# A change to a kernel

A Trainium2 kernel in Tile for eight cores. Each change is traced through the code before it is run; then its result is given, and at the end why.

## The inputs

From the reference program:

~~~python
D_MODEL = 2048
BATCH = 1
SEQ = 256
DEPTH = 1
SSM_EXPAND = 2
D_INNER = SSM_EXPAND * D_MODEL
SSM_HEAD_DIM = 64
SSM_HEADS = D_INNER // SSM_HEAD_DIM
SSM_GROUPS = 8
SSM_HEADS_PER_GROUP = SSM_HEADS // SSM_GROUPS
SSM_STATE = 128
SSM_CONV = 4
SSM_CHUNK = 256
D_XBC = D_INNER + 2 * SSM_GROUPS * SSM_STATE
ATTN_HEAD_DIM = 128
ATTN_HEADS = D_MODEL // ATTN_HEAD_DIM
D_ATTN = ATTN_HEADS * ATTN_HEAD_DIM
MOBA_BLOCK = 256
MOBA_TOPK = 3
MOBA_QCHUNK = 32
REL_BUCKETS = 32
REL_MAX_DIST = 128
D_FF = 5632
FFN_CONV = 3
EPS = 1e-6
IN_SPLITS = (D_INNER, D_XBC, SSM_HEADS, D_ATTN, D_ATTN, D_ATTN, 2 * D_MODEL)
D_IN_PROJ = sum(IN_SPLITS)
kernel_name = "hybrid_ssd_moba_convffn"
_drawn_inputs = setup_float32
def setup_float32(seed: int = 0) -> dict:
    key = jax.random.key(0)
    ks = jax.random.split(key, 24)
    f32 = jnp.float32
    def nrm(k, shape, scale):
        return jax.random.normal(k, shape, f32) * scale
    dt0 = jnp.exp(jax.random.uniform(ks[5], (DEPTH, SSM_HEADS), f32, math.log(1e-3), math.log(1e-1)))
    return {
        "x": nrm(ks[0], (BATCH, SEQ, D_MODEL), 1.0),
        "attn_norm_w": 1.0 + nrm(ks[1], (DEPTH, D_MODEL), 0.02),
        "w_in": nrm(ks[2], (DEPTH, D_MODEL, D_IN_PROJ), D_MODEL ** -0.5),
        "b_gate": nrm(ks[3], (DEPTH, 2 * D_MODEL), 0.02),
        "ssm_conv_w": nrm(ks[4], (DEPTH, SSM_CONV, D_XBC), SSM_CONV ** -0.5),
        "ssm_conv_b": nrm(ks[6], (DEPTH, D_XBC), 0.02),
        "ssm_dt_bias": dt0 + jnp.log(-jnp.expm1(-dt0)),
        "ssm_a_log": jnp.log(jax.random.uniform(ks[7], (DEPTH, SSM_HEADS), f32, 1.0, 16.0)),
        "ssm_d": 1.0 + nrm(ks[8], (DEPTH, SSM_HEADS), 0.1),
        "ssm_norm_w": 1.0 + nrm(ks[9], (DEPTH, D_INNER), 0.02),
        "q_norm_w": 1.0 + nrm(ks[10], (DEPTH, ATTN_HEAD_DIM), 0.02),
        "k_norm_w": 1.0 + nrm(ks[11], (DEPTH, ATTN_HEAD_DIM), 0.02),
        "rel_bias": nrm(ks[12], (REL_BUCKETS, ATTN_HEADS), 0.5),
        "w_ssm_out": nrm(ks[13], (DEPTH, D_INNER, D_MODEL), D_INNER ** -0.5),
        "w_attn_out": nrm(ks[14], (DEPTH, D_ATTN, D_MODEL), D_ATTN ** -0.5),
        "w_out": nrm(ks[15], (DEPTH, D_MODEL, D_MODEL), D_MODEL ** -0.5),
        "ffn_norm_w": 1.0 + nrm(ks[16], (DEPTH, D_MODEL), 0.02),
        "w_up": nrm(ks[17], (DEPTH, D_MODEL, 2 * D_FF), D_MODEL ** -0.5),
        "ffn_conv_w": nrm(ks[18], (DEPTH, FFN_CONV, 2 * D_FF), FFN_CONV ** -0.5),
        "ffn_conv_b": nrm(ks[19], (DEPTH, 2 * D_FF), 0.02),
        "w_down": nrm(ks[20], (DEPTH, D_FF, D_MODEL), D_FF ** -0.5),
    }
def setup_float32(seed=0):
    import zlib
    import numpy as np
    out = dict(_drawn_inputs(seed))
    spreads = {}
    factors = {'attn_norm_w': 3.18,
     'b_gate': 8.0,
     'ssm_conv_b': 3.889,
     'ssm_norm_w': 5.463,
     'q_norm_w': 8.0,
     'k_norm_w': 8.0,
     'ffn_norm_w': 4.356,
     'ffn_conv_b': 4.303,
     'ssm_d': 42.442}
    for name, (base, spread) in spreads.items():
        noise = np.random.default_rng([zlib.crc32(name.encode()), seed]).standard_normal(out[name].shape)
        drawn = base * np.exp(spread * noise) if base else spread * noise
        out[name] = __import__('jax').numpy.asarray(drawn.astype(out[name].dtype))
    for name, factor in factors.items():
        out[name] = (out[name] * factor).astype(out[name].dtype)
    return out
def setup_inputs():
    return {k: jnp.asarray(v).astype(jnp.bfloat16) for k, v in setup_float32(0).items()}
~~~

## The kernel

This version passes the check below. Parts that the changes do not touch are left out, as marked.

~~~python
import math
import ml_dtypes
import numpy as np
import concourse.bass as bass
from concourse import mybir
AX = ("core_a", "core_b", "hbm")
F32 = mybir.dt.float32
BF = mybir.dt.bfloat16
ACT = mybir.ActivationFunctionType
ALU = mybir.AluOpType
D = 2048
S = 256
KT = 16
NEG = -1e30
EPS = 1e-6
OFF_Z, OFF_X = 0, 4096
OFF_B, OFF_C = 8192, 9216
OFF_DT = 10240
OFF_Q = 10304
OFF_K, OFF_V = OFF_Q + 2048, OFF_Q + 4096
OFF_G = OFF_Q + 6144
GROUPS = [list(range(8))]
# ... lines 23 to 35 left out
def _bucket(dist):
    n = np.maximum(dist, 0)
    nf = np.maximum(n, 1).astype(np.float32)
    large = 16 + (np.log(nf / np.float32(16)) / np.float32(math.log(8)) * np.float32(16)).astype(np.int32)
    large = np.minimum(large, 31)
    return np.where(n < 16, n, large)
def _consts():
# ... lines 43 to 50 left out
    for h in range(8):
        for part in range(3):
            big[part * 8 + h, h * 128:(h + 1) * 128] = 1.0
    dist = 255 - np.arange(384)
    bk = _bucket(dist)
    for j in range(384):
        big[bk[j] if dist[j] >= 0 else 32, 1024 + j] = 1.0
    return bf.astype(ml_dtypes.bfloat16), big.astype(ml_dtypes.bfloat16)
def kernel(tc, ins, outs):
    nc = tc.nc
    V, A, P, T, SY = nc.vector, nc.scalar, nc.gpsimd, nc.tensor, nc.sync
# ... lines 62 to 66 left out
    def cols(w, off, n, stride):
        return w[0][:, bass.ds(ps_ * stride + off, n)].rearrange("(k p) n -> p k n", p=128)
    from contextlib import ExitStack
    with ExitStack() as root:
        root.enter_context(tc.manual_schedule(engines={mybir.EngineType.PE, mybir.EngineType.Activation, mybir.EngineType.DVE, mybir.EngineType.Pool, mybir.EngineType.SP}))
        const = root.enter_context(tc.tile_pool(name="const", bufs=1))
        wts = root.enter_context(tc.tile_pool(name="wts", bufs=1))
        exch = root.enter_context(tc.tile_pool(name="exch", bufs=1))
        keep = root.enter_context(tc.tile_pool(name="keep", bufs=1))
        dram = root.enter_context(tc.tile_pool(name="dram", bufs=1, space=bass.MemoryType.DRAM))
        pmm = root.enter_context(tc.tile_pool(name="pmm", bufs=4, space=bass.MemoryType.PSUM))
        paux = root.enter_context(tc.tile_pool(name="paux", bufs=4, space=bass.MemoryType.PSUM))
        def mm_ps(name):
            return pmm.tile([128, 512], F32, tag="mm", name=name)
        def aux_ps(name, dt=F32):
            return paux.tile([128, 512 if dt == F32 else 1024], dt, tag="aux", name=name)
        ph1 = ExitStack()
        p1 = ph1.enter_context(tc.tile_pool(name="p1", bufs=1))
        p0 = ph1.enter_context(tc.tile_pool(name="p0", bufs=1))
        wz = p1.tile([128, 256], BF, name="wz")
        V.memset(wz[:], 0.0)
        pw = paux.tile([128, 512], F32, tag="aux", name="ps_warm")
        for _ in range(14):
            T.matmul(pw[:, 0:256], lhsT=wz[:, 0:128], rhs=wz[:], start=True, stop=True)
        dum = p1.tile([128, 1], BF, name="dum")
        chain = []
        def after(inst, dep, why):
            tc.add_manual_dep(inst.ins, dep.ins.name, mybir.DependencyInfo(mybir.DependencyClass.Sync, mybir.DependencyReason.DATA), reason=why)
        def wdma(dst, src, depth=3):
            d = SY.dma_start(out=dst, in_=src)
            if len(chain) >= depth:
                after(d, chain[-depth], "bounded weight prefetch depth")
            chain.append(d)
            return d
        cbf = const.tile([128, 512], BF, name="cbf")
        ident, triu, ones, tmask = cbf[:, 0:128], cbf[:, 128:256], cbf[:, 256:384], cbf[:, 128:512]
        x = p0.tile([128, 2, D], BF, name="x", offset=0)
        xin = ins["x"][0].rearrange("(t p) n -> p t n", p=128)
        v1 = const.tile([16, 128], BF, name="v1")
# ... lines 106 to 113 left out
        va = const.tile([6, 5, 128], BF, name="va")
        dtb = const.tile([128, 2, 8], BF, name="dtb")
        cw = ins["ssm_conv_w"][0]
        cb_ = ins["ssm_conv_b"][0]
        vc = const.tile([8, 128], BF, name="vc")
        qkb = const.tile([128, 2, 128], BF, name="qkb")
        tab = const.tile([64, 2], BF, name="tab")
        cbig = const.tile([128, 1408], BF, name="cbig")
        P.memset(cbig[32:64, 0:1024], 0.0)
        P.memset(cbig[64:128, 0:1024], 0.0)
        dcol = const.tile([128, 4], BF, name="dcol")
        sel, oh = cbig[:, 0:1024], cbig[0:64, 1024:1408]
        vg = const.tile([6, 128], BF, name="vg")
        xsl = p1.tile([128, 2, 256], BF, name="xsl")
        vb = const.tile([11, 4, 128], BF, name="vb")
# ... lines 129 to 164 left out
        def sdma(n):
            with nc.allow_non_contiguous_dma(reason="few tiny vectors"):
                for _ in range(min(n, len(smalls_))):
                    d, sr = smalls_.pop(0)
                    SY.dma_start(out=d, in_=sr)
        w_in = ins["w_in"]
        def wt(off, shape, name, dt=BF):
            return wts.tile(shape, dt, name=name, offset=off)
        w_dt = const.tile([128, KT, 8], BF, name="w_dt")
# ... lines 174 to 178 left out
        w_k = wt(49152, [128, KT, 256], "w_k")
        w_v = wt(57344, [128, KT, 256], "w_v")
        w_g = wt(65536, [128, 2, KT, 256], "w_g")
        for q in range(4):
            if q == 0:
                for i in range(2):
                    SY.dma_start(out=w_xs[:, 2 * i:2 * i + 2, :], in_=cols(w_in, OFF_X, 512, 512)[:, 2 * i:2 * i + 2, :])
            else:
                wdma(w_xs[:, 4 * q:4 * q + 4, :], cols(w_in, OFF_X, 512, 512)[:, 4 * q:4 * q + 4, :])
            if q == 1:
# ... lines 189 to 200 left out
        wdma(w_c[:], cols(w_in, OFF_C, 128, 128))
        for w_, off in ((w_q, OFF_Q), (w_k, OFF_K), (w_v, OFF_V)):
            for q in range(2):
                wdma(w_[:, 8 * q:8 * q + 8, :], cols(w_in, off, 256, 256)[:, 8 * q:8 * q + 8, :])
# ... lines 205 to 209 left out
        xpad = p1.tile([128, 2, 4, 256], BF, name="xpad")
        onec = const.tile([128, 1], F32, name="onec")
        V.memset(onec[:], 1.0)
        mhalf = const.tile([128, 1], F32, name="mhalf")
        V.memset(mhalf[:], -0.5)
        spl = p1.tile([128, 2, 128], BF, name="spl")
        P.memset(spl[:], 0.0)
        P.memset(xpad[:], 0.0)
        def rsqrt(dst, src, n):
            P.tensor_tensor(dst, src, mhalf[:].to_broadcast([128, n]), ALU.pow)
        def hilo(dst, src):
            V.tensor_copy(dst[:, 0, :], src)
            V.tensor_tensor(dst[:, 1, :], src, dst[:, 0, :], ALU.subtract)
        def bcast(ps, hl, i):
            for part in range(2):
                T.matmul(ps, lhsT=hl[:, part, i:i + 1].to_broadcast([128, 128]), rhs=ident, start=(part == 0), stop=(part == 1))
        anw = const.tile([128, 16], F32, name="anw")
        ssq = p1.tile([128, 2, 2], F32, name="ssq")
        rx = p1.tile([128, 2], F32, name="rx")
        junk = p0.tile([128, 2, 1024], BF, name="junk", offset=8192)
        hT = p1.tile([128, KT, S], BF, name="hT")
        def x_T(g):
            pt = aux_ps(f"ps_xT{g}", BF)
            pt = pt[:, 0:512].rearrange("p (k n) -> p k n", k=2)
            for t in range(2):
                for j in range(2):
                    T.transpose(pt[:, j, t * 128:(t + 1) * 128], x[:, t, (2 * g + j) * 128:(2 * g + j + 1) * 128], ident)
            if g == 0:
                ps1 = aux_ps("ps_v1", BF)
                T.transpose(ps1[:, 0:16], v1[:], ident[0:16, 0:16])
                V.tensor_copy(anw[:], ps1[:, 0:16])
            for j in range(2):
                k = 2 * g + j
                if g % 2 == 1:
                    A.activation(hT[:, k, :], pt[:, j, :], ACT.Copy, scale=anw[:, k:k + 1])
                else:
                    V.tensor_scalar(hT[:, k, :], pt[:, j, :], anw[:, k:k + 1], None, ALU.mult)
        pxs = [mm_ps(f"ps_xs{j}") for j in range(4)]
        def xs_part(k0, k1):
            for j in range(4):
                for k in range(k0, k1):
                    T.matmul(pxs[j][:, 0:S], lhsT=w_xs[:, k, j * 128:(j + 1) * 128], rhs=hT[:, k, :], start=(k == 0), stop=(k == KT - 1))
        def xs_quarter(q):
            xs_part(4 * q, 4 * q + 4)
# ... lines 254 to 270 left out
        rbx = p1.tile([128, S], F32, name="rbx")
        rxh = p1.tile([128, 2, 2], BF, name="rxh")
        hilo(rxh, rx[:])
        e1s = exch.tile([128, 8, 4, S], BF, name="e1s", offset=0)
        e1a = exch.tile([128, 8, 2, S], BF, name="e1a", offset=16384)
        ctx1 = tc.collective(replica_groups=GROUPS, shared_outs=[e1s[:], e1a[:]], sems=2)
        cc = ctx1.__enter__()
        xsT = p1.tile([128, 4, S], BF, name="xsT")
        bcT = p1.tile([128, 2, S], BF, name="bcT")
        vav = const.tile([128, 40], F32, name="vav")
        cvw = lambda k, j: vav[:, 8 * k + j:8 * k + j + 1]
        cvb = lambda j: vav[:, 32 + j:33 + j]
        def proj(w, ps):
            for k in range(KT):
                T.matmul(ps, lhsT=w(k), rhs=hT[:, k, :], start=(k == 0), stop=(k == KT - 1))
        def conv_a(ps):
            u0 = p1.tile([128, S], F32, tag="u0", name="u0", bufs=4)
            V.tensor_tensor(u0[:], ps, rbx[:], ALU.mult)
            return u0
        def conv_b(j, u0):
            acc = p1.tile([128, S], F32, tag="acc", name="acc", bufs=4)
            A.activation(acc[:], u0[:], ACT.Identity, bias=cvb(j), scale=cvw(3, j))
            return acc
        def conv_c(j, u0, acc):
            for sh in (1, 2, 3):
                V.scalar_tensor_tensor(acc[:, sh:S], u0[:, 0:S - sh], cvw(3 - sh, j), acc[:, sh:S], ALU.mult, ALU.add)
# ... lines 297 to 303 left out
        for k in range(5):
            T.transpose(pva[:, 8 * k:8 * k + 6], va[:, k, :], ident[0:6, 0:6])
        V.tensor_copy(vav[:].rearrange("p (k j) -> p k j", k=5)[:, :, 0:6], pva[:, 0:40].rearrange("p (k j) -> p k j", k=5)[:, :, 0:6])
        pdt = aux_ps("ps_dt")
# ... lines 308 to 310 left out
        def conv_pair(js, us, accs, shs=(1, 2, 3)):
            for sh in shs:
                for j, u0, acc in zip(js, us, accs):
                    V.scalar_tensor_tensor(acc[:, sh:S], u0[:, 0:S - sh], cvw(3 - sh, j), acc[:, sh:S], ALU.mult, ALU.add)
        u = [None] * 6
        ac = [None] * 6
        dtr = p1.tile([128, 2, 8], F32, name="dtr")
        dt = p1.tile([128, 2, 8], F32, name="dt")
        dte = p1.tile([128, 2, 8], F32, name="dte")
        dtA = p1.tile([128, 2, 8], F32, name="dtA")
        aneg = p1.tile([128, 8], F32, name="aneg")
# ... lines 322 to 335 left out
        rx2 = p1.tile([128, 2], F32, name="rx2")
        acs = p1.tile([128, 2, 8], F32, name="acs")
        nacs = p1.tile([128, 2, 8], F32, name="nacs")
        res = p1.tile([128, 2, 8], F32, name="res")
        dtp = p1.tile([128, 2, 24], BF, name="dtp")
        def split3(dst, src):
            P.tensor_copy(dst[:, :, 0:8], src[:])
            P.tensor_tensor(res[:], src[:], dst[:, :, 0:8], ALU.subtract)
            P.tensor_copy(dst[:, :, 8:16], res[:])
            P.tensor_tensor(res[:], res[:], dst[:, :, 8:16], ALU.subtract)
            P.tensor_copy(dst[:, :, 16:24], res[:])
        tabb = const.tile([64, 2, 128], BF, name="tabb")
# ... lines 348 to 350 left out
        def small_acs():
            pac = aux_ps("ps_acs")
            T.matmul(pac[:, 0:24], lhsT=triu, rhs=dtp[:, 0, :], start=True, stop=True)
            T.matmul(pac[:, 24:48], lhsT=ones, rhs=dtp[:, 0, :], start=True, stop=False)
            T.matmul(pac[:, 24:48], lhsT=triu, rhs=dtp[:, 1, :], start=False, stop=True)
            V.tensor_reduce(acs[:], pac[:, 0:48].rearrange("p (t a h) -> p t h a", t=2, a=3), mybir.AxisListType.X, ALU.add)
            P.tensor_scalar(nacs[:], acs[:], -1.0, None, ALU.mult)
            split3(spl, acs)
        splT = p1.tile([128, S], BF, name="splT")
        def small_spl():
            psp = aux_ps("ps_spl", BF)
            for t in range(2):
                T.transpose(psp[:, 128 * t:128 * t + 128], spl[:, t, :], ident)
            V.tensor_copy(splT[:], psp[:, 0:S])
        def small_x(t):
            pxx = aux_ps(f"ps_X{t}", BF)
            for j in range(4):
                T.transpose(pxx[:, j * 128:(j + 1) * 128], xsT[:, j, t * 128:(t + 1) * 128], ident)
            for j in range(4):
                dst = xpad[:, t, j, :].rearrange("p (q e) -> p q e", q=4)[:, 0::3, :]
                src = pxx[:, j * 128:(j + 1) * 128].rearrange("p (q e) -> p q e", q=2)
                V.tensor_tensor(dst, src, dt[:, t, 2 * j:2 * j + 2].unsqueeze(2).to_broadcast([128, 2, 64]), ALU.mult)
        cbt = p1.tile([128, 384], BF, name="cbt")
        def small_cb():
            pcb = aux_ps("ps_cb")
            T.matmul(pcb[:, 0:256], lhsT=bcT[:, 0, 0:128], rhs=bcT[:, 1, :], start=True, stop=True)
            T.matmul(pcb[:, 256:384], lhsT=bcT[:, 0, 128:256], rhs=bcT[:, 1, 128:256], start=True, stop=True)
            V.tensor_tensor(cbt[:], pcb[:, 0:384], tmask, ALU.mult)
        tz = p1.tile([128, 2, 384], BF, name="tz")
        tzd = dram.tile([2, 128 * 384], BF, name="tzd")
        bt = p1.tile([128, 2, 256], BF, name="bt")
        nrw = const.tile([128, 8], F32, name="nrw")
        dcf = const.tile([128, 4], F32, name="dcf")
        wbc = const.tile([128, 2, 128], F32, name="wbc")
        nrmw = lambda j: nrw[:, j:j + 1]
        def small_tz():
            for h in range(2):
                ptz = aux_ps(f"ps_tz{h}")
                T.matmul(ptz[:, 0:384], lhsT=tabb[:, h, :], rhs=oh, start=True, stop=True)
                A.activation(tz[:, h, :], ptz[:, 0:384], ACT.Copy)
        def tz_dma():
            for h in range(2):
                P.dma_start(out=tzd[h].rearrange("(p n) -> p n", p=128), in_=tz[:, h, :])
            for h in range(2):
                P.dma_start(out=bt[:, h, :], in_=tzd[h, 127:127 + 128 * 383].rearrange("(p r) -> p r", r=383)[:, 0:256])
        def small_vc():
            pvc = aux_ps("ps_vc", BF)
            T.transpose(pvc[:, 0:4], vc[0:4, :], ident[0:4, 0:4])
            V.tensor_copy(nrw[:, 0:4], pvc[:, 0:4])
            V.tensor_copy(dcf[:], dcol[:])
            V.tensor_scalar(wbc[:, 0, :], qkb[:, 0, :], 128.0 ** -0.5, None, ALU.mult)
            V.tensor_copy(wbc[:, 1, :], qkb[:, 1, :])
        yz = p0.tile([128, 4, S], F32, name="yz", offset=6144)
        ex = p0.tile([128, 8, 384], BF, name="ex", offset=0)
        mx = p0.tile([128, 8, 384], BF, name="mx", offset=10240)
        def decay(h):
            pa = aux_ps(f"ps_al{h}")
            T.matmul(pa[:, 0:256], lhsT=sel[:, h * 128:(h + 1) * 128], rhs=splT[:], start=True, stop=True)
            dm = p1.tile([128, 384], F32, tag="dm", name="dm", bufs=2)
            for t, (a, b) in enumerate(((0, 256), (256, 384))):
                src = pa[:, 0:256] if t == 0 else pa[:, 128:256]
                if h in (1, 4):
                    A.activation(dm[:, a:b], src, ACT.Relu, bias=acs[:, t, h:h + 1], scale=-1.0)
                else:
                    V.tensor_scalar(dm[:, a:b], src, nacs[:, t, h:h + 1], 0.0, ALU.add, ALU.min)
            A.activation(ex[:, h, :], dm[:], ACT.Exp, scale=-1.0 if h in (1, 4) else 1.0)
        def decay_m(h):
            eng = P if h in (5, 7) else V
            eng.tensor_tensor(mx[:, h, :], ex[:, h, :], cbt[:], ALU.mult)
        qs = p1.tile([128, 2, 4], F32, name="qs")
        sqj = p1.tile([128, 128], BF, name="sqj")
        qn = [p1.tile([128, 4, 128], F32, name=f"qn{t}") for t in range(2)]
        qhl = [p1.tile([128, 2, 4, 128], BF, name=f"qhl{t}") for t in range(2)]
        qkT = p1.tile([128, 2, 4, S], BF, name="qkT")
        vtok = p1.tile([128, 2, 256], BF, name="vtok")
        pqk = [None, None]
        def tokproj(t, w, ps, k0=0, k1=KT):
            for k in range(k0, k1):
                T.matmul(ps, lhsT=hT[:, k, t * 128:(t + 1) * 128], rhs=w[:, k, :], start=(k == 0), stop=(k == KT - 1))
        def qk_sq(t, h):
            A.activation(sqj[:], pqk[t][:, h * 128:(h + 1) * 128], ACT.Square, accum_out=qs[:, t, h:h + 1])
        qr = p1.tile([128, 2, 4], F32, name="qr")
        def qk_pow(t):
            V.tensor_scalar(qs[:, t, :], qs[:, t, :], rx2[:, t:t + 1], EPS, ALU.mult, ALU.add)
            rsqrt(qr[:, t, :], qs[:, t, :], 4)
        def qk_apply(t):
            V.tensor_scalar(qr[:, t, :], qr[:, t, :], rx[:, t:t + 1], None, ALU.mult)
            for h in range(4):
                V.scalar_tensor_tensor(qn[t][:, h, :], pqk[t][:, h * 128:(h + 1) * 128], qr[:, t, h:h + 1], wbc[:, h // 2, :], ALU.mult, ALU.mult)
            A.activation(qhl[t][:, 0], qn[t][:], ACT.Copy)
        def qk_lo(t, eng=V):
            eng.tensor_tensor(qhl[t][:, 1], qn[t][:], qhl[t][:, 0], ALU.subtract)
        def qk_T(t):
            ptq = aux_ps(f"ps_qT{t}", BF).rearrange("p (a h n) -> p a h n", a=2, h=4)
            for a in range(2):
                for h in range(4):
                    T.transpose(ptq[:, a, h, :], qhl[t][:, a, h, :], ident)
            for a in range(2):
                dst = qkT[:, a, :, t * 128:(t + 1) * 128]
                if t == 1 and a == 0:
                    A.activation(dst, ptq[:, a], ACT.Copy)
                else:
                    V.tensor_copy(dst, ptq[:, a])
        ysq = p1.tile([128, 4, S], BF, name="ysq")
        yg = p1.tile([128, 4, S], BF, name="yg")
        def ssm_y(j):
            py = aux_ps(f"ps_y{j}")
            for q in range(2):
                h = 2 * j + q
                T.matmul(py[:, 0:256], lhsT=xpad[:, 0, j, q * 128:(q + 1) * 128], rhs=mx[:, h, 0:256], start=(q == 0), stop=False)
                T.matmul(py[:, 128:256], lhsT=xpad[:, 1, j, q * 128:(q + 1) * 128], rhs=mx[:, h, 256:384], start=False, stop=(q == 1))
            V.scalar_tensor_tensor(yz[:, j, :], xsT[:, j, :], dcf[:, j:j + 1], py[:, 0:256], ALU.mult, ALU.add)
        def ssm_y2(j):
            V.tensor_tensor(yz[:, j, :], yz[:, j, :], sz[:, j, :], ALU.mult)
            A.activation(ysq[:, j, :], yz[:, j, :], ACT.Square)
        sz = p1.tile([128, 4, S], BF, name="sz")
        pz = [mm_ps(f"ps_z{j}") for j in range(4)]
        def z_quarter(q):
            for j in range(4):
                for k in range(4 * q, 4 * q + 4):
                    T.matmul(pz[j][:, 0:S], lhsT=w_z[:, k, j * 128:(j + 1) * 128], rhs=hT[:, k, :], start=(k == 0), stop=(k == KT - 1))
        def proj_part(w, ps, k0, k1):
            for k in range(k0, k1):
                T.matmul(ps, lhsT=w[:, k, :], rhs=hT[:, k, :], start=(k == 0), stop=(k == KT - 1))
# ... lines 475 to 491 left out
        pb_ = mm_ps("ps_b")
        proj_part(w_b, pb_[:, 0:S], 0, 8)
        decay(0)
        decay(1)
        proj_part(w_b, pb_[:, 0:S], 8, 16)
        u[4] = conv_a(pb_[:, 0:S])
        ac[4] = conv_b(4, u[4])
        decay(2)
        decay(3)
        pc_ = mm_ps("ps_c")
        proj_part(w_c, pc_[:, 0:S], 0, 8)
        decay(4)
        decay(5)
        proj_part(w_c, pc_[:, 0:S], 8, 16)
        u[5] = conv_a(pc_[:, 0:S])
        ac[5] = conv_b(5, u[5])
        decay(6)
        decay(7)
        conv_pair((4, 5), u[4:6], ac[4:6])
        for j in range(2):
            A.activation(bcT[:, j, :], ac[4 + j][:], ACT.Silu)
        for j in range(4):
            A.activation(sz[:, j, :], yz[:, j, :], ACT.Silu)
        pqk[0] = mm_ps("ps_qk0")
        tokproj(0, w_q, pqk[0][:, 0:256])
        tokproj(0, w_k, pqk[0][:, 256:512])
        pqk[1] = mm_ps("ps_qk1")
        tokproj(1, w_q, pqk[1][:, 0:256], 0, 12)
        small_cb()
        small_vc()
        for h in range(8):
            decay_m(h)
        for h in range(4):
            qk_sq(0, h)
        qk_pow(0)
        tokproj(1, w_q, pqk[1][:, 0:256], 12, 16)
        tokproj(1, w_k, pqk[1][:, 256:512], 0, 8)
        for j in range(4):
            ssm_y(j)
            if j >= 1:
                ssm_y2(j - 1)
        ssm_y2(3)
        tokproj(1, w_k, pqk[1][:, 256:512], 8, 16)
        for h in range(4):
            qk_sq(1, h)
        pv = mm_ps("ps_v")
        tokproj(0, w_v, pv[:, 0:256], 0, 8)
        pyn = aux_ps("ps_yn")
        for t in range(2):
            for j in range(4):
                T.matmul(pyn[:, t:t + 1], lhsT=ysq[:, j, t * 128:(t + 1) * 128], rhs=ones[:, 0:1], start=(j == 0), stop=(j == 3))
        ryc = p1.tile([128, 2], F32, name="ryc")
        V.tensor_scalar(ryc[:], pyn[:, 0:2], 1.0 / 512, EPS, ALU.mult, ALU.add)
        rsqrt(ryc[:], ryc[:], 2)
        tokproj(0, w_v, pv[:, 0:256], 8, 16)
        qk_pow(1)
        qk_apply(0)
        ryh = p1.tile([128, 2, 2], BF, name="ryh")
        hilo(ryh, ryc[:])
        qk_apply(1)
        qk_lo(0)
        tokproj(1, w_v, pv[:, 256:512])
        pry = aux_ps("ps_ry")
        for t in range(2):
            bcast(pry[:, t * 128:(t + 1) * 128], ryh, t)
        qk_lo(1, P)
        for j in range(4):
            last_yg = V.scalar_tensor_tensor(yg[:, j, :], yz[:, j, :], nrmw(j), pry[:, 0:S], ALU.mult, ALU.mult)
        inc_s = cc.remote_dma_broadcast_einops(e1s[:], yg[:], remote_sem=cc.sems[0], repeat="R p m f -> S p R m f")
        for t in range(2):
            A.activation(vtok[:, t, :], pv[:, 256 * t:256 * t + 256], ACT.Copy, scale=rx[:, t:t + 1])
        w_so = wt(0, [128, 32, 256], "w_so")
        w_ao = wt(16384, [128, 16, 256], "w_ao")
        w_o = wt(24576, [128, 16, 256], "w_o")
        w_u1 = wt(32768, [128, 16, 768], "w_u1")
        w_u2 = wt(75776, [128, 16, 384], "w_u2")
        w_u0 = wt(88064, [128, 16, 256], "w_u0")
        kpn = lambda w: w[0].rearrange("(k p) n -> p k n", p=128)
        for q in range(4):
            wdma(w_so[:, 8 * q:8 * q + 8, :], kpn(ins["w_ssm_out"])[:, 8 * q:8 * q + 8, :])
        d_ao, d_o = kpn(ins["w_attn_out"]), kpn(ins["w_out"])
        wdma(w_ao[:, 0:8, :], d_ao[:, 0:8, :])
        after(wdma(w_ao[:, 8:16, :], d_ao[:, 8:16, :]), last_yg, "the exchange goes first")
        wdma(w_o[:, 0:8, :], d_o[:, 0:8, :])
        w_up = ins["w_up"]
        ucol = lambda off, n: w_up[0][:, bass.ds(ps_ * 704 + off, n)].rearrange("(k p) n -> p k n", p=128)
        up_chunks = [(w_o[:, 8:16, :], d_o[:, 8:16, :])]
        for q in range(2):
            up_chunks.append((w_u0[:, 8 * q:8 * q + 8, :], ucol(5632, 256)[:, 8 * q:8 * q + 8, :]))
        for q in range(2):
            up_chunks.append((w_u1[:, 8 * q:8 * q + 8, 0:320], ucol(0, 320)[:, 8 * q:8 * q + 8, :]))
        for q in range(4):
            up_chunks.append((w_u1[:, 4 * q:4 * q + 4, 320:768], ucol(5632 + 256, 448)[:, 4 * q:4 * q + 4, :]))
        for q in range(4):
            up_chunks.append((w_u2[:, 4 * q:4 * q + 4, :], ucol(320, 384)[:, 4 * q:4 * q + 4, :]))
        def up_load(n, gate_inst=None, depth=2):
            for i in range(n):
                d_ = wdma(*up_chunks.pop(0), depth=depth)
                if i == 0 and gate_inst is not None:
                    after(d_, gate_inst, "the exchange goes first")
        gate = keep.tile([128, 2, 2, S], BF, name="gate")
        hbg = const.tile([128, 4], F32, name="hbg")
        fnc = const.tile([128, 2], F32, name="fnc")
        fnw = lambda j: fnc[:, j:j + 1]
        def small_vg():
            pvg = aux_ps("ps_vg", BF)
            T.transpose(pvg[:, 0:6], vg[:], ident[0:6, 0:6])
            A.activation(hbg[:], pvg[:, 0:4], ACT.Copy, scale=0.5)
            A.activation(fnc[:], pvg[:, 4:6], ACT.Copy)
        def gate_part(ps, b, m, k0, k1):
            for k in range(k0, k1):
                T.matmul(ps[:, 0:S], lhsT=w_g[:, b, k, m * 128:(m + 1) * 128], rhs=hT[:, k, :], start=(k == 0), stop=(k == KT - 1))
        def gate_mm(b, m):
            ps = mm_ps(f"ps_g{b}{m}")
            proj(lambda k: w_g[:, b, k, m * 128:(m + 1) * 128], ps[:, 0:S])
            return ps
        def gate_post(b, m, ps):
            gr = p1.tile([128, S], F32, tag="u0", name="gr", bufs=4)
            V.tensor_tensor(gr[:], ps[:, 0:S], rbx[:], ALU.mult)
            A.activation(gr[:], gr[:], ACT.Tanh, bias=hbg[:, 2 * b + m:2 * b + m + 1], scale=0.5)
            P.tensor_scalar(gate[:, b, m, :], gr[:], 0.5, 0.5, ALU.mult, ALU.add)
        ao = p1.tile([128, 2, S], BF, name="ao")
        segs = ((0, 128, 0, 128), (128, 384, 128, 256))
        sc = [None, None]
        prs = [None, None]
        prT = [None, None]
        def scores(h):
            sc[h] = aux_ps(f"ps_sc{h}")
            qh, kh = qkT[:, 0, h, :], qkT[:, 0, 2 + h, :]
            ql, kl = qkT[:, 1, h, :], qkT[:, 1, 2 + h, :]
            for (o0, o1, q0, k1) in segs:
                T.matmul(sc[h][:, o0:o1], lhsT=qh[:, q0:q0 + 128], rhs=kh[:, 0:k1], start=True, stop=False)
                T.matmul(sc[h][:, o0:o1], lhsT=qh[:, q0:q0 + 128], rhs=kl[:, 0:k1], start=False, stop=False)
                T.matmul(sc[h][:, o0:o1], lhsT=ql[:, q0:q0 + 128], rhs=kh[:, 0:k1], start=False, stop=False)
                T.matmul(sc[h][:, o0:o1], lhsT=ident, rhs=bt[:, h, 256 - k1:256], start=False, stop=True)
        def softmax(h):
            pr = p1.tile([128, 384], BF, tag="pr", name="pr", bufs=2)
            st = p1.tile([128, 6], F32, tag="st", name="st", bufs=2)
            for t, (a, b) in enumerate(((0, 128), (128, 384))):
                V.tensor_reduce(st[:, t:t + 1], sc[h][:, a:b], mybir.AxisListType.X, ALU.max, negate=True)
                A.activation(pr[:, a:b], sc[h][:, a:b], ACT.Exp, bias=st[:, t:t + 1], accum_out=st[:, 2 + t:3 + t])
            prs[h] = (pr, st)
        def softmax2(h):
            pr, st = prs[h]
            V.reciprocal(st[:, 4:6], st[:, 2:4])
            for t, (a, b) in enumerate(((0, 128), (128, 384))):
                V.tensor_scalar(pr[:, a:b], pr[:, a:b], st[:, 4 + t:5 + t], None, ALU.mult)
        def probs_T(h):
            pr = prs[h][0]
            ppt = aux_ps(f"ps_pT{h}", BF)
            for b in range(3):
                T.transpose(ppt[:, b * 128:(b + 1) * 128], pr[:, b * 128:(b + 1) * 128], ident)
            prT[h] = p1.tile([128, 384], BF, tag="prT", name="prT", bufs=2)
            V.tensor_copy(prT[h][:], ppt[:, 0:384])
        def attn_out(h):
            po = aux_ps(f"ps_o{h}")
            T.matmul(po[:, 0:256], lhsT=vtok[:, 0, h * 128:(h + 1) * 128], rhs=prT[h][:, 0:256], start=True, stop=False)
            T.matmul(po[:, 128:256], lhsT=vtok[:, 1, h * 128:(h + 1) * 128], rhs=prT[h][:, 256:384], start=False, stop=True)
            return A.activation(ao[:, h, :], po[:, 0:256], ACT.Copy)
        HV = 128
        NA = 160
        half = lambda hf: slice(hf * HV, hf * HV + HV)
        pop = {}
        def out_ssm(hf, m, k0=0, k1=32):
            if k0 == 0:
                pop[hf, m] = mm_ps(f"ps_op{hf}{m}")
            for k in range(k0, k1):
                T.matmul(pop[hf, m][:, 0:128], lhsT=w_so[:, k, m * 128:(m + 1) * 128], rhs=e1s[:, k // 4, k % 4, half(hf)], start=(k == 0), stop=(k == 31))
        xres = keep.tile([128, 2, S], F32, name="xres")
        vbv = const.tile([128, 64], F32, name="vbv")
        fcw = lambda k, j: vbv[:, 16 * k + j:16 * k + j + 1]
        fcb = lambda j: vbv[:, 48 + j:49 + j]
        def small_late():
            pxr = aux_ps("ps_xr", BF)
            for m in range(2):
                for t in range(2):
                    T.transpose(pxr[:, m * 256 + t * 128:m * 256 + t * 128 + 128], xsl[:, t, m * 128:(m + 1) * 128], ident)
            A.activation(xres[:], pxr[:, 0:512].rearrange("p (m n) -> p m n", m=2), ACT.Copy)
            pvb = aux_ps("ps_vb", BF)
            for k in range(4):
                T.transpose(pvb[:, 16 * k:16 * k + 11], vb[:, k, :], ident[0:11, 0:11])
            A.activation(vbv[:].rearrange("p (k j) -> p k j", k=4)[:, :, 0:11], pvb[:, 0:64].rearrange("p (k j) -> p k j", k=4)[:, :, 0:11], ACT.Copy)
        small_vg()
        small_late()
        g00 = mm_ps("ps_g00")
        gate_part(g00, 0, 0, 0, 10)
        qk_T(0)
        qk_T(1)
        gate_part(g00, 0, 0, 10, KT)
        gate_post(0, 0, g00)
        scores(0)
        softmax(0)
        scores(1)
        softmax(1)
        softmax2(0)
        softmax2(1)
        g01 = gate_mm(0, 1)
        g10 = gate_mm(1, 0)
        probs_T(0)
        probs_T(1)
        g11 = mm_ps("ps_g11")
        for k in range(8):
            T.matmul(g11[:, 0:S], lhsT=w_g[:, 1, k, 128:256], rhs=hT[:, k, :], start=(k == 0), stop=False)
        attn_out(0)
        last_ao = attn_out(1)
        inc_a = cc.remote_dma_broadcast_einops(e1a[:], ao[:], remote_sem=cc.sems[1], repeat="R p m f -> S p R m f")
        up_load(3, last_ao)
        for k in range(8, KT):
            T.matmul(g11[:, 0:S], lhsT=w_g[:, 1, k, 128:256], rhs=hT[:, k, :], start=False, stop=(k == KT - 1))
        gate_post(0, 1, g01)
        gate_post(1, 0, g10)
        gate_post(1, 1, g11)
        cc.wait_inc(cc.sems[0], inc_s, acquire=[e1s[:]])
        out_ssm(0, 0)
        out_ssm(0, 1)
        cc.wait_inc(cc.sems[1], inc_a, acquire=[e1a[:]])
        ctx1.__exit__(None, None, None)
        ph1.close()
        p2 = root.enter_context(tc.tile_pool(name="p2", bufs=1, reuse_waits="tile"))
        e2 = [p2.tile([128, 8, 2, HV], BF, name=f"e2{i}") for i in range(2)]
        e3 = [[p2.tile([128, 8, HV], BF, name=f"e3{i}{m}") for m in range(2)] for i in range(2)]
        e3s = [p2.tile([128, 8, 2], BF, name=f"e3s{i}") for i in range(2)]
        ctx2 = tc.collective(replica_groups=GROUPS, shared_outs=[e2[0][:], e2[1][:], e3[0][0][:], e3[0][1][:], e3[1][0][:], e3[1][1][:], e3s[0][:], e3s[1][:]], sems=8)
        cc = ctx2.__enter__()
        ypay = [p2.tile([128, 2, HV], BF, name=f"ypay{i}") for i in range(2)]
        hpay = [p2.tile([128, 2, HV], BF, name=f"hpay{i}") for i in range(2)]
        spay = [p2.tile([128, 2], BF, name=f"spay{i}") for i in range(2)]
        x1 = keep.tile([128, 2, S], F32, name="x1")
        x1h = p2.tile([128, 2, 2, S], BF, name="x1h")
        def x1_split(hf):
            P.tensor_copy(x1h[:, 0, :, half(hf)], x1[:, :, half(hf)])
            P.tensor_tensor(x1h[:, 1, :, half(hf)], x1[:, :, half(hf)], x1h[:, 0, :, half(hf)], ALU.subtract)
        HB = "R p m f -> S p R m f"
        sqx = p2.tile([128, 2, S], BF, name="sqx")
        def out_attn(hf):
            for m in range(2):
                for k in range(16):
                    T.matmul(pop[hf, m][:, 128:256], lhsT=w_ao[:, k, m * 128:(m + 1) * 128], rhs=e1a[:, k // 2, k % 2, half(hf)], start=(k == 0), stop=(k == 15))
                t1 = p2.tile([128, HV], F32, tag="t1", name="t1", bufs=2)
                t2 = p2.tile([128, HV], F32, tag="t2", name="t2", bufs=2)
                V.tensor_tensor(t1[:], pop[hf, m][:, 0:128], gate[:, 0, m, half(hf)], ALU.mult)
                V.tensor_tensor(t2[:], pop[hf, m][:, 128:256], gate[:, 1, m, half(hf)], ALU.mult)
                last = V.tensor_tensor(ypay[hf][:, m, :], t1[:], t2[:], ALU.add)
            inc = cc.remote_dma_broadcast_einops(e2[hf][:], ypay[hf][:], remote_sem=cc.sems[hf], repeat=HB)
            up_load(2 if hf == 0 else 3, last)
            cc.wait_inc(cc.sems[hf], inc, acquire=[e2[hf][:]])
        def out_w(hf):
            for m in range(2):
                ps = aux_ps(f"ps_wo{hf}{m}")
                for k in range(16):
                    T.matmul(ps[:, 0:128], lhsT=w_o[:, k, m * 128:(m + 1) * 128], rhs=e2[hf][:, k // 2, k % 2, :], start=(k == 0), stop=(k == 15))
                V.tensor_tensor(x1[:, m, half(hf)], ps[:, 0:128], xres[:, m, half(hf)], ALU.add)
                last_h = V.tensor_scalar(hpay[hf][:, m, :], x1[:, m, half(hf)], fnw(m), None, ALU.mult)
                A.activation(sqx[:, m, half(hf)], x1[:, m, half(hf)], ACT.Square)
                inc = cc.remote_dma_broadcast_einops(e3[hf][m][:], hpay[hf][:, m, :], remote_sem=cc.sems[4 + 2 * hf + m], repeat="R p f -> S p R f")
                if m == 1:
                    up_load(2 if hf == 0 else 3, last_h)
                cc.wait_inc(cc.sems[4 + 2 * hf + m], inc, acquire=[e3[hf][m][:]])
            return last_h
        def out_stat(hf):
            pq = aux_ps(f"ps_sx{hf}")
            for m in range(2):
                T.matmul(pq[:, 0:1], lhsT=sqx[:, m, half(hf)], rhs=ones[:, 0:1], start=(m == 0), stop=(m == 1))
            V.tensor_copy(spay[hf][:, 0:1], pq[:, 0:1])
            V.tensor_tensor(spay[hf][:, 1:2], pq[:, 0:1], spay[hf][:, 0:1], ALU.subtract)
            inc = cc.remote_dma_broadcast_einops(e3s[hf][:], spay[hf][:], remote_sem=cc.sems[2 + hf], repeat="R p f -> S p R f")
            cc.wait_inc(cc.sems[2 + hf], inc, acquire=[e3s[hf][:]])
        rb = p2.tile([128, S], F32, name="rb")
        ssx = p2.tile([128, 2], F32, name="ssx")
        rbh = [p2.tile([128, 2, 1], BF, name=f"rbh{i}") for i in range(2)]
        def out_r(hf):
            c = ssx[:, hf:hf + 1]
            V.tensor_reduce(c, e3s[hf][:], mybir.AxisListType.XY, ALU.add)
            V.tensor_scalar(c, c, 1.0 / D, EPS, ALU.mult, ALU.add)
            rsqrt(c, c, 1)
            hilo(rbh[hf], c)
        def out_rb(hf):
            prb = aux_ps(f"ps_rb{hf}")
            bcast(prb[:, 0:128], rbh[hf], 0)
            A.activation(rb[:, half(hf)], prb[:, 0:128], ACT.Copy)
        out_attn(0)
        out_ssm(1, 0)
        out_ssm(1, 1, 0, 20)
        out_w(0)
        out_ssm(1, 1, 20, 32)
        out_stat(0)
        x1_split(0)
        out_attn(1)
        e4 = [[exch.tile([128, 8, 3, HV], BF, name=f"e4{i}{p}", offset=12288 * i + 6144 * p) for p in range(2)] for i in range(2)]
        e5 = p2.tile([128, 8, 256], BF, name="e5")
        e5a = p2.tile([128, 8, NA], BF, name="e5a")
        e5b = p2.tile([128, 8, 256 - NA], BF, name="e5b")
        apay = [[p2.tile([128, 3, HV], BF, name=f"apay{i}{p}") for p in range(2)] for i in range(2)]
        for i in range(2):
            P.memset(apay[i][0][64:128, 2, :], 0.0)
        pb = p2.tile([128, 11, S + 2], F32, name="pb")
        P.memset(pb[:, :, 0:2], 0.0)
        JO = (0, 6, 1, 7, 5, 8, 9, 10, 2, 3, 4)
        PIECE = {0: (0, 0), 1: (0, 1), 5: (0, 2), 2: (1, 0), 3: (1, 1), 4: (1, 2)}
        sg = {}
        upv = {}
        def up_mm(hf, i, mid=None):
            j = JO[i]
            ps = mm_ps(f"ps_u{hf}_{j}") if i % 2 == 0 else aux_ps(f"ps_u{hf}_{j}")
            for i_, k in enumerate(list(range(0, KT, 2)) + list(range(1, KT, 2))):
                if i_ == 14 and mid is not None:
                    mid()
                if j in (6, 7):
                    lw = w_u0[:, k, (j - 6) * 128:(j - 5) * 128]
                elif j in (2, 3, 4):
                    lw = w_u2[:, k, (j - 2) * 128:(j - 1) * 128]
                else:
                    o_ = {0: 0, 1: 128, 5: 256, 8: 384, 9: 512, 10: 640}[j]
                    lw = w_u1[:, k, o_:o_ + 128]
                T.matmul(ps[:, 0:HV], lhsT=lw, rhs=e3[hf][k % 2][:, k // 2, :], start=(i_ == 0), stop=(i_ == KT - 1))
            return ps
        def up_post(hf, i, ps):
            j = JO[i]
            o = 2 + hf * HV
            V.tensor_tensor(pb[:, j, o:o + HV], ps[:, 0:HV], rb[:, hf * HV:hf * HV + HV], ALU.mult)
            ua = p2.tile([128, HV], F32, tag="ua", name="ua", bufs=14)
            A.activation(ua[:], pb[:, j, o:o + HV], ACT.Identity, bias=fcb(j), scale=fcw(2, j))
            if i > 4:
                return ua, None
            ub = p2.tile([128, HV], F32, tag="ub", name="ub", bufs=4)
            A.activation(ub[:], pb[:, j, o - 1:o - 1 + HV], ACT.Copy, scale=fcw(1, j))
            return ua, ub
        def up_post2(hf, i, ua):
            j = JO[i]
            o = 2 + hf * HV
            ua, ub = ua
            V.scalar_tensor_tensor(ua[:], pb[:, j, o - 2:o - 2 + HV], fcw(0, j), ua[:], ALU.mult, ALU.add)
            if ub is None:
                V.scalar_tensor_tensor(ua[:], pb[:, j, o - 1:o - 1 + HV], fcw(1, j), ua[:], ALU.mult, ALU.add)
            else:
                P.tensor_tensor(ua[:], ua[:], ub[:], ALU.add)
            if j < 5:
                g = p2.tile([128, HV], F32, tag="sg", name="sg", bufs=4)
                A.activation(g[:], ua[:], ACT.Silu)
                sg[hf, j] = g
                if j > 1:
                    pc, sl = PIECE[j]
                    P.tensor_tensor(apay[hf][pc][:, sl, :], g[:], upv.pop((hf, j))[:], ALU.mult)
                    if j == 4:
# ... lines 836 to 841 left out
            else:
                g = p2.tile([128, HV], F32, tag="sg", name="sg", bufs=4)
                A.activation(g[0:64, :], ua[0:64, :], ACT.Silu)
                up = p2.tile([128, HV], F32, tag="up5", name="up5", bufs=2)
                A.activation(up[0:64, :], ua[64:128, :], ACT.Copy)
                P.tensor_tensor(apay[hf][0][0:64, 2, :], g[0:64, :], up[0:64, :], ALU.mult)
                send_act(hf, 0)
        def send_act(hf, pc):
            inc = cc.remote_dma_broadcast_einops(e4[hf][pc][:], apay[hf][pc][:], remote_sem=cc.sems[2 * hf + pc], repeat=HB)
            cc.wait_inc(cc.sems[2 * hf + pc], inc, acquire=[e4[hf][pc][:]])
        pend = []
        pend2 = []
        def drain(n_keep, depth=3):
            while len(pend) > n_keep:
                hf, i, ps = pend.pop(0)
                pend2.append((hf, i, up_post(hf, i, ps)))
                while len(pend2) > depth:
                    up_post2(*pend2.pop(0))
        for i in range(3):
            pend.append((0, i, up_mm(0, i)))
        out_r(0)
        out_rb(0)
        pend.append((0, 3, up_mm(0, 3)))
        drain(2)
        last_h = out_w(1)
        w_d0 = wt(57344, [128, 6, 6, 256], "w_d0")
        w_d1 = wt(0, [128, 2, 6, 256], "w_d1")
        wdv = ins["w_down"][0].rearrange("(c r) n -> c r n", c=8)
        for dst, c0, cn in ((w_d0, 0, 6), (w_d1, 6, 2)):
            for c in range(cn):
                d_ = wdma(dst[:, c, 0:2, :], wdv[c0 + c, 0:256, :].rearrange("(j p) n -> p j n", p=128), depth=6)
                if c0 + c == 0:
                    after(d_, last_h, "keep the fabric free for the x1 exchange")
                wdma(dst[:, c, 2:5, :], wdv[c0 + c, 320:704, :].rearrange("(j p) n -> p j n", p=128), depth=6)
            wdma(dst[0:64, :, 5, :], wdv[c0:c0 + cn, 256:320, :].rearrange("c p n -> p c n"), depth=6)
            P.memset(dst[64:128, :, 5, :], 0.0)
        drain(1)
        pend.append((0, 4, up_mm(0, 4, mid=lambda: out_stat(1))))
        drain(1)
        x1_split(1)
        for i in range(5, 8):
            pend.append((0, i, up_mm(0, i)))
            drain(1)
        out_r(1)
        ctx2.__exit__(None, None, None)
        ctx3 = tc.collective(replica_groups=GROUPS, shared_outs=[e4[0][0][:], e4[0][1][:], e4[1][0][:], e4[1][1][:], e5[:], e5a[:], e5b[:]], sems=7)
        cc = ctx3.__enter__()
        for i in range(8):
            pend.append((1, i, up_mm(1, i)))
            if i == 1:
                out_rb(1)
            drain(1)
        for hf in range(2):
            for i in range(8, 11):
                pend.append((hf, i, up_mm(hf, i)))
                drain(0, 1)
        while pend2:
            up_post2(*pend2.pop(0))
        order = [(r, j) for j in (0, 1, 5, 2, 3, 4) for r in range(8)]
        outv = out[0].rearrange("p (r f) -> p r f", r=8)
        def down(hf, c0, c1, po, dst, sem):
            ts_ = half(hf)
            for m in range(2):
                a, b = max(c0, m * 128), min(c1, m * 128 + 128)
                if a < b:
                    for part in range(2):
                        T.matmul(po[:, a - c0:b - c0], lhsT=x1h[:, part, m, ts_], rhs=ident[:, a - m * 128:b - m * 128], start=(a == c0 and part == 0), stop=False)
            for n_, (r, j) in enumerate(order):
                wd = w_d0[:, r] if r < 6 else w_d1[:, r - 6]
                pc, sl = PIECE[j]
                T.matmul(po[:, 0:c1 - c0], lhsT=e4[hf][pc][:, r, sl, :], rhs=wd[:, j, c0:c1], start=False, stop=(n_ == 47))
            ob = p2.tile([128, c1 - c0], BF, name=f"ob{hf}{c0}")
            A.activation(ob[:], po[:, 0:c1 - c0], ACT.Copy)
            inc = cc.remote_dma_broadcast_einops(dst[:], ob[:], remote_sem=cc.sems[sem], repeat="R p f -> S p R f")
            cc.wait_inc(cc.sems[sem], inc, acquire=[dst[:]])
            with nc.allow_non_contiguous_dma(reason="column pieces of the output"):
                SY.dma_start(out=outv[ts_, :, c0:c1], in_=dst[:])
        down(0, 0, 256, mm_ps("ps_dn0"), e5, 4)
        down(1, 0, NA, mm_ps("ps_dn1"), e5a, 5)
        down(1, NA, 256, mm_ps("ps_dn2"), e5b, 6)
        ctx3.__exit__(None, None, None)
~~~

## The check

Each version is built for the chip and then run in the instruction-level simulator with its race detector on. The run must end, and the outputs must be finite and agree with the reference within bounds. A version can fail by a data race, a semaphore race, a deadlock, NaN or inf, wrong values, a read of memory that it has not written, or a refusal by the build. The simulator fills memory that was never written with NaN and refuses most reads of bytes that still belong to an earlier tile. Tile gives a tile its slot at its first write; tiles of one tag take their slots in the order in which the code first writes them, while other ready work may be reordered; a deadlock over slots is found when the kernel is built.

## Change 1, to the kernel above

~~~diff
--- before.py
+++ after.py
@@ -535,7 +535,7 @@
         for h in range(4):
             qk_sq(1, h)
         pv = mm_ps("ps_v")
-        tokproj(0, w_v, pv[:, 0:256], 0, 8)
+        tokproj(0, w_v, pv[:, 0:256])
         pyn = aux_ps("ps_yn")
         for t in range(2):
             for j in range(4):
@@ -543,7 +543,6 @@
         ryc = p1.tile([128, 2], F32, name="ryc")
         V.tensor_scalar(ryc[:], pyn[:, 0:2], 1.0 / 512, EPS, ALU.mult, ALU.add)
         rsqrt(ryc[:], ryc[:], 2)
-        tokproj(0, w_v, pv[:, 0:256], 8, 16)
         qk_pow(1)
         qk_apply(0)
         ryh = p1.tile([128, 2, 2], BF, name="ryh")
@@ -580,8 +579,10 @@
             up_chunks.append((w_u0[:, 8 * q:8 * q + 8, :], ucol(5632, 256)[:, 8 * q:8 * q + 8, :]))
         for q in range(2):
             up_chunks.append((w_u1[:, 8 * q:8 * q + 8, 0:320], ucol(0, 320)[:, 8 * q:8 * q + 8, :]))
-        for q in range(4):
-            up_chunks.append((w_u1[:, 4 * q:4 * q + 4, 320:768], ucol(5632 + 256, 448)[:, 4 * q:4 * q + 4, :]))
+        for q in range(2):
+            up_chunks.append((w_u1[:, 8 * q:8 * q + 8, 512:768], ucol(5632 + 448, 256)[:, 8 * q:8 * q + 8, :]))
+        for q in range(2):
+            up_chunks.append((w_u1[:, 8 * q:8 * q + 8, 320:512], ucol(5632 + 256, 192)[:, 8 * q:8 * q + 8, :]))
         for q in range(4):
             up_chunks.append((w_u2[:, 4 * q:4 * q + 4, :], ucol(320, 384)[:, 4 * q:4 * q + 4, :]))
         def up_load(n, gate_inst=None, depth=2):
@@ -717,10 +718,9 @@
         hpay = [p2.tile([128, 2, HV], BF, name=f"hpay{i}") for i in range(2)]
         spay = [p2.tile([128, 2], BF, name=f"spay{i}") for i in range(2)]
         x1 = keep.tile([128, 2, S], F32, name="x1")
-        x1h = p2.tile([128, 2, 2, S], BF, name="x1h")
+        x1h = p2.tile([128, 2, S], BF, name="x1h")
         def x1_split(hf):
-            P.tensor_copy(x1h[:, 0, :, half(hf)], x1[:, :, half(hf)])
-            P.tensor_tensor(x1h[:, 1, :, half(hf)], x1[:, :, half(hf)], x1h[:, 0, :, half(hf)], ALU.subtract)
+            P.tensor_copy(x1h[:, :, half(hf)], x1[:, :, half(hf)])
         HB = "R p m f -> S p R m f"
         sqx = p2.tile([128, 2, S], BF, name="sqx")
         def out_attn(hf):
@@ -786,7 +786,7 @@
             P.memset(apay[i][0][64:128, 2, :], 0.0)
         pb = p2.tile([128, 11, S + 2], F32, name="pb")
         P.memset(pb[:, :, 0:2], 0.0)
-        JO = (0, 6, 1, 7, 5, 8, 9, 10, 2, 3, 4)
+        JO = (0, 6, 1, 7, 9, 10, 5, 8, 2, 3, 4)
         PIECE = {0: (0, 0), 1: (0, 1), 5: (0, 2), 2: (1, 0), 3: (1, 1), 4: (1, 2)}
         sg = {}
         upv = {}
@@ -888,7 +888,7 @@
         cc = ctx3.__enter__()
         for i in range(8):
             pend.append((1, i, up_mm(1, i)))
-            if i == 1:
+            if i == 2:
                 out_rb(1)
             drain(1)
         for hf in range(2):
@@ -904,8 +904,7 @@
             for m in range(2):
                 a, b = max(c0, m * 128), min(c1, m * 128 + 128)
                 if a < b:
-                    for part in range(2):
-                        T.matmul(po[:, a - c0:b - c0], lhsT=x1h[:, part, m, ts_], rhs=ident[:, a - m * 128:b - m * 128], start=(a == c0 and part == 0), stop=False)
+                    T.matmul(po[:, a - c0:b - c0], lhsT=x1h[:, m, ts_], rhs=ident[:, a - m * 128:b - m * 128], start=(a == c0), stop=False)
             for n_, (r, j) in enumerate(order):
                 wd = w_d0[:, r] if r < 6 else w_d1[:, r - 6]
                 pc, sl = PIECE[j]
~~~

### Trace

1. The diff, hunk by hunk.
 - `tokproj(0, w_v, pv[:, 0:256])` replaces two half-loops. It touches PSUM tile `ps_v` and the PE order around `ps_yn`.
 - `up_chunks`: four loads of `w_u1[..., 320:768]` become two of columns 512:768 and two of 320:512.
 - `x1h` loses its low part: shape [128, 2, S], one Pool copy per half.
 - `JO` becomes `(0, 6, 1, 7, 9, 10, 5, 8, 2, 3, 4)`. It touches the tags `ua`, `ub`, `sg` and the keys of `upv`.
 - `out_rb(1)` moves from `i == 1` to `i == 2` in the half-1 loop. It touches `rb[:, 128:256]` and PSUM tile `ps_rb1`.
 - `down` issues one residual matmul per `m` instead of two.

2. The `w_v` projection. The old calls ran k 0..7 and then 8..15, with `start=(k == 0)` and `stop=(k == KT - 1)`. The new call runs 0..15 with the same flags. Is anything on PE now stuck behind it? The `pyn` matmuls, the next on PE, need `ysq`, which comes from `ssm_y2`. Nothing feeding `w_v` or `hT` depends on `pyn`. `pv[:, 256:512]` still gets its own group later, and its `start` comes after the first group's last matmul in both versions. This hunk only changes timing.

3. The weight chunks. Column 320 of `w_u1` maps to source offset 5632 + 256, so column 512 maps to 5632 + 256 + 192 = 5632 + 448. The new slice `ucol(5632 + 448, 256)` fills 512:768 and `ucol(5632 + 256, 192)` fills 320:512. For q = 0, 1, `8 * q:8 * q + 8` covers all 16 k. The mapping is right and every column is written.
 Count: old 1+2+2+4+4 = 13, new 1+2+2+2+2+4 = 13. The `up_load` calls take 3, then 2 and 2 (half 0 of `out_attn` and `out_w`), then 3 and 3: 13 in all.
 Is a chunk loaded after its reader in code order? `out_w(0)` takes columns 512:768 (j = 9, 10) and `out_attn(1)` takes both pieces of 320:512 plus one of `w_u2`. Both come before the first `up_mm`. j = 8 (offset 384) spans 384:512, j = 9 spans 512:640 and j = 10 spans 640:768. j = 5 spans 256:384, which straddles 0:320 and 320:512, both loaded by then.

4. `x1h`. `x1_split(hf)` writes `x1h[:, :, half(hf)]` from `x1[:, :, half(hf)]`; both operands are [128, 2, 128] in SBUF, legal for Pool. `down` reads `x1h[:, m, ts_]`, written for both halves beforehand. What is lost is the bf16 remainder of the residual, of relative size about 2^-9, comparable to the rounding of the bf16 output `ob`. The tile shrinks by 1024 bytes per partition, so space is not at risk.

5. The residual matmuls. `down(0, 0, 256)`: m = 0 has a = 0, start True; m = 1 has a = 128, start False. By the Trainium skill's PSUM page, a starting matmul clears the bits of the whole bank, so m = 1 overwrites columns 128:256 where bits are clear. `down(1, 0, 160)`: a = 0 starts, then a = 128, b = 160. `down(1, 160, 256)`: m = 0 has a = 160, b = 128 and is skipped; m = 1 has a = 160 = c0 and starts. Each group therefore still has one start, on its first matmul.

6. `JO` and the product order. j = 0, 6, 1, 7 keep their places, then 9, 10, 5, 8. j = 2, 3, 4 still come last, so `upv.pop((hf, j))` still follows the `up_post2` of j = 8, 9, 10. Part of `up_post2` is left out, so where `upv` is filled is not visible. The split `if i > 4` now gives a `ub` to j = 9 at i = 4, and j = 5 at i = 6 takes the two-step path with `ub is None`. Both paths compute the same sum.

7. Tag `ua`, `bufs=14`. If `upv` holds `ua` tiles, could a slot be waited for in a cycle? First writes are numbered 0..7 (half 0), 8..15 (half 1), 16..18 (half 0, j = 2, 3, 4), 19..21. j = 9 is now number 4, where it was 6. Under strict rotation, number 18 would take the slot of number 4. Number 4's last reader would be `up_post2` of number 17 (j = 3), which is written after `up_post` of 18 because `drain(0, 1)` keeps one entry in `pend2`. That `up_post2` needs a Silu that sits behind number 18's Identity on ACT: a cycle.
 If slots come from a free pool instead, number 18 sees six held `ua` tiles plus one or two in flight out of 14, and there is no cycle. The scheduler is described as taking slots from a free pool, and the lines filling `upv` are not shown. This stays a possibility, not a finding.

8. `out_rb(1)`. The writer of `rb` is `A.activation(rb[:, half(hf)], prb[:, 0:128], ACT.Copy)`, so `rb[:, 128:256]` is written only by `out_rb(1)`. The reader is `up_post(1, i, ps)`: `V.tensor_tensor(pb[:, j, o:o + HV], ps[:, 0:HV], rb[:, hf * HV:hf * HV + HV], ALU.mult)`. Which `drain` first pops a half-1 entry?
 - Three entries (0,0), (0,1), (0,2), then (0,3); `drain(2)` pops (0,0) and (0,1), leaving (0,2), (0,3).
 - After `out_w(1)`, `drain(1)` pops (0,2).
 - (0,4) is appended; `drain(1)` pops (0,3).
 - i = 5, 6, 7 pop (0,4), (0,5), (0,6), leaving (0,7).
 - Half-1 loop, i = 0: (1,0) is appended; `drain(1)` pops (0,7). Left: (1,0).
 - i = 1: (1,1) is appended, length 2, so `drain(1)` pops (1,0) and calls `up_post(1, 0, ps)`, which reads `rb[:, 128:256]`.
 - i = 2: (1,2) is appended, and only now `out_rb(1)` runs, before `drain(1)` pops (1,1).
 In the old code `out_rb(1)` stood at i = 1 ahead of that `drain(1)`, so the write preceded the read by exactly one statement.

9. Can anything rescue that read? `rb` is one p2 tile with bufs=1, given its slot by `out_rb(0)`, which writes columns 0:128 only. No printed line sets columns 128:256 earlier; there is no memset of `rb`. Dependencies follow the order in which the code records accesses, so the later ACT write is ordered after the DVE read as a write-after-read. It cannot move ahead. The read therefore meets unwritten bytes of `rb`, in space that p2 takes over from earlier pools, on every schedule and every core. Entries (1,1) to (1,10) come after the write and are fine.

10. PSUM order around the moved call. `ps_rb1` (tag `aux`) still follows `ps_u1_6` (i = 1, `aux`), and `ps_u1_1` (i = 2) uses tag `mm`. The `aux` order is unchanged, so four slots do not close a loop here.

11. Weighing. The `rb` read at (1,0) is certain from the printed lines. The `ua` slot cycle would be met earlier, at build, but only under strict rotation and on unseen lines. The remaining hunks hold. Forecast: the version fails on the read of `rb[:, 128:256]` before its first write. If the simulator does not refuse that read, the same bytes would appear as NaN in `pb`.

Verdict before the run: it reads memory that it has not written, or goes out of bounds (chance of passing: 3 in 100).

### Result

The version read memory that it had not written, or went out of bounds.

~~~text
concourse.bass_interp.WorkerFailure: Worker process crashed during simulation: 1 (exit code 1), 4 (exit code 1), 5 (exit code 1), 6 (exit code 1), 8 (exit code 1)
Worker 1 raised RuntimeError: Attempt to read data for sbuf tensor rb_1235 (id: 140) accessed memory that's potentially conflicting with
- gr_1016 (line 610, id: 113)
(The other workers' errors are in this exception's `raised`, and on stderr.)
~~~

## Trying a fix

Steps 8 and 9 of the trace found this fault: with `if i == 2:`, entry (1,0) reads `rb[:, 128:256]` before `out_rb(1)` writes it. The message names that tile, `rb_1235` (id 140), over bytes last held by `gr_1016` (id 113), a `p1` tile from `gate_post`. The call must precede the `drain(1)` of i = 1.

~~~diff
--- before.py
+++ after.py
@@ -889,5 +889,5 @@
         for i in range(8):
             pend.append((1, i, up_mm(1, i)))
-            if i == 2:
+            if i == 1:
                 out_rb(1)
             drain(1)
~~~

With `out_rb(1)` back at i == 1, the ACT write of `rb[:, 128:256]` precedes the `drain(1)` that pops (1,0), so every half-1 reader follows it. No tile, byte or semaphore is added. What remains is what the first fault may have hidden: the new `JO` order, whose filling of `upv` is not printed, and the dropped bf16 remainder of the residual, which should stay within bounds. Both look minor. Chance of passing: 88 in 100.

The patched version passed the check.

The run confirms the cure: the write of `rb[:, 128:256]` again precedes its first reader. The patch gives up the later place of `out_rb(1)` and keeps the other hunks, none of which was tested alone; the patched version was not run on a chip. "The call must precede the `drain(1)` of i = 1" is too strict: it must precede the pop of (1,0), which a repair could also have delayed.

## Why change 1 failed

The rule comes from the task's check: most reads of bytes that still belong to an earlier tile are refused. Before the change, `out_rb(1)` standing ahead of `drain(1)` at i = 1 protected this read.

The result on a chip would be wrong too (not run): by the code, VectorE would scale `pb` for j = 0 by bytes that are not the norm factor.

The trace in hindsight. The forecast was right, and by the real cause. Step 8 decided it by counting `pend`; step 9 closed it with the missing writer.

Step 11 is false where it says that the same bytes "would appear as NaN in `pb`". The message puts `gr` on the conflicting bytes, and `gr` was written earlier; NaN fills only memory never written. Where the two overlap, the read would bring stale `gr` data.

Step 7's possible `ua` cycle rested on unseen `upv` lines and assumed rotation. The patched version keeps the new `JO`, `bufs=14` and `drain(0, 1)`, so its pass settles that no such deadlock is found. It also shows that the outputs stay within the check's bounds without the `x1h` remainder of step 4.

To carry over. When a call that fills part of a tile is moved inside a loop with a deferred queue, count the queue entry by entry and find which trip pops the first reader of that part; a write one trip late leaves the read on bytes that the tile has not written, which may still belong to an earlier tile.
